# A change to a kernel

A Trainium2 kernel in raw Bass. Each change is traced through the code before it is run; then its result is given, and at the end why.

## The inputs

From the reference program:

~~~python
D_MODEL = 1024
BATCH = 1
SEQ = 512
DEPTH = 1
D_MIX = D_MODEL
D_REC = D_MIX // 2
D_ATT = D_MIX - D_REC
N_LRU_BLOCKS = 8
LRU_BLOCK = D_REC // N_LRU_BLOCKS
LRU_C = 8.0
CONV_WIDTH = 4
HEAD_DIM = 64
N_HEADS = D_ATT // HEAD_DIM
DILATED_PATTERNS = ((128, 1), (512, 4), (2048, 16))
ROPE_THETA = 10000.0
NORM_EPS = 1e-6
NEG_INF = -1e30
D_IN_PROJ = 2 * D_REC + 4 * D_ATT
SPLIT_IDX = (D_REC, 2 * D_REC, 2 * D_REC + D_ATT, 2 * D_REC + 2 * D_ATT, 2 * D_REC + 3 * D_ATT)
GRID_W = 64
CTX_LEN = 256
N_BRANCH = 3
BRANCH_WIDTH = D_MODEL // 2
POOL_WINDOWS = (2, 4, 8, 16)
POOL_GROUPS = len(POOL_WINDOWS)
POOL_GROUP_DIM = BRANCH_WIDTH // POOL_GROUPS
DIFF_HEAD_DIM = 64
DIFF_HEADS = BRANCH_WIDTH // (2 * DIFF_HEAD_DIM)
DIFF_V_DIM = 2 * DIFF_HEAD_DIM
DIFF_QK_WIDTH = DIFF_HEADS * 2 * DIFF_HEAD_DIM
DIFF_V_WIDTH = DIFF_HEADS * DIFF_V_DIM
ROPE_AXIS_FREQS = DIFF_HEAD_DIM // 4
Q_BLOCK = 128
RWKV_HEAD = 64
RWKV_HEADS = BRANCH_WIDTH // RWKV_HEAD
DECAY_LORA = 64
def setup_inputs(seed=0):
    out = dict(first_inputs(seed))
    for name, value in second_inputs(seed + 1).items():
        if name != "x":
            out[name + "_2"] = value
    return out
def setup_inputs(seed=0):
    import zlib
    import numpy as np
    out = dict(_drawn_inputs(seed))
    spreads = {}
    factors = {'conv_b': 3.531,
     'b_rg_a': 8.0,
     'b_rg_x': 8.0,
     'norm1_g_2': 4.24,
     'norm2_g_2': 3.234,
     'pool_scale_2': 3.405,
     'q_norm_g_2': 8.0,
     'k_norm_g_2': 8.0,
     'lambda_qk_2': 4.548,
     'subln_g_2': 27.596,
     'decay_w2_2': 6.55,
     'aaa_a0_2': 2.711,
     'aaa_a2_2': 3.628,
     'k_k_2': 22.417,
     'k_a_2': 3.399,
     'gn_w_2': 43.028,
     'gn_b_2': 64.0}
    for name, (base, spread) in spreads.items():
        noise = np.random.default_rng([zlib.crc32(name.encode()), seed]).standard_normal(out[name].shape)
        drawn = base * np.exp(spread * noise) if base else spread * noise
        out[name] = jnp.asarray(drawn.astype(out[name].dtype))
    for name, factor in factors.items():
        out[name] = (out[name] * factor).astype(out[name].dtype)
    return out
~~~

## The kernel

This version passes the check below. Parts that the changes do not touch are left out, as marked.

~~~python
import math
from contextlib import ExitStack
import numpy as np
import concourse.bass as bass
from concourse import mybir
F = mybir.dt.float32
I32 = mybir.dt.int32
U32 = mybir.dt.uint32
ALU = mybir.AluOpType
ACT = mybir.ActivationFunctionType
AX = mybir.AxisListType.X
D = 1024
S = 512
# ... lines 14 to 19 left out
EPS = 1e-6
# ... lines 21 to 35 left out
CONST_SPEC = [
    ("ident", 128), ("ones", 128), ("blk64", 128), ("perm1", 128), ("perm2", 128), ("tri", 128),
# ... lines 38 to 58 left out
class Count:
    def __init__(self, sem):
        self.sem, self.n, self.at = sem, 0, {}
    def up(self, *name):
        self.n += 16
        self.at[name] = self.n
        return self.sem, 16
    def __getitem__(self, name):
        return self.sem, self.at.get(name if isinstance(name, tuple) else (name,), 0)
class Line:
    def __init__(self, sem, chain):
        self.sem, self.chain, self.at = sem, chain, {}
# ... lines 71 to 73 left out
    def wait_ge(self, *tokens):
        for sem, value in tokens:
            if value > self.seen.get(id(sem), 0):
                self.seen[id(sem)] = value
                self.e.wait_ge(sem, value)
    def then_inc(self, *name):
        if not self.chain:
            self.ins.then_inc(self.sem, 1)
            self.n += 1
        assert self.dry or self.at[name] == self.n, name
        assert not self.dry or name not in self.at, name
        self.at[name] = self.n
        return self
    def mark(self, *name):
        self.at[name] = self.n
    def last(self):
        return self.sem, self.n
    def __getitem__(self, name):
        name = name if isinstance(name, tuple) else (name,)
        return self.sem, self.at.get(name, 0) if self.dry else self.at[name]
# ... lines 94 to 112 left out
    def tt(self, out, a, b, op):
        self.begins()
        return self.ends(self.e.tensor_tensor(out, a, b, op))
    def ts(self, out, a, s1, s2, op0, op1=None):
        self.begins()
        if s2 is None:
            return self.ends(self.e.tensor_scalar(out, a, s1, None, op0))
        return self.ends(self.e.tensor_scalar(out, a, s1, s2, op0, op1))
    def stt(self, out, a, s, b, op0, op1):
        self.begins()
        return self.ends(self.e.scalar_tensor_tensor(out=out, in0=a, scalar=s, in1=b, op0=op0, op1=op1))
# ... lines 124 to 126 left out
    def rec(self, out, a):
        self.begins()
        return self.ends(self.e.reciprocal(out, a))
# ... lines 130 to 132 left out
    def red(self, out, a, op, negate=None):
        self.begins()
        return self.ends(self.e.tensor_reduce(out, a, AX, op, negate=negate))
# ... lines 136 to 150 left out
    def act(self, out, a, func, **kw):
        self.begins()
        return self.ends(self.e.activation(out, a, func, **kw))
    def mm(self, out, lhs, rhs, start, stop):
        return self.ends(self.e.matmul(out, lhs, rhs, start=start, stop=stop))
    def tr(self, out, a, ident):
        return self.ends(self.e.transpose(out, a, ident))
# ... lines 158 to 163 left out
    def take(self, ring, *name):
        i = self.turn.get(ring, 0)
        self.turn[ring] = i + 1
        banks = ring[i % len(ring)]
        banks = banks if isinstance(banks, tuple) else (banks,)
        tokens = [t for b in banks if self.who[b] is not None for t in self.freed.get(self.who[b], ())]
        for b in banks:
            self.who[b] = name
        if len(banks) == 1:
            self.place[name] = self.tile[:, banks[0], :]
        else:
            self.place[name] = self.tile[:, banks[0]:banks[-1] + 1, :].rearrange("p a b -> p (a b)")
        return tokens
    def __getitem__(self, name):
        return self.place[name if isinstance(name, tuple) else (name,)]
    def free(self, token, *name):
        self.freed[name] = (token,)
# ... lines 181 to 195 left out
    def get(self, w, dt=None, **dims):
        a = self.t[:, self.top:self.top + w]
        self.top += w
        assert self.top <= self.n, (self.top, self.n)
        if dt is not None:
            a = a.bitcast(dt)
        if dims:
            names = " ".join(dims)
            a = a.rearrange(f"p ({names}) -> p {names}", **dims)
        return a
def bc(ap, n):
    return ap.unsqueeze(2).broadcast_to([128, ap.shape[1], n])
def bm(ap, n):
    return ap.unsqueeze(1).broadcast_to([128, n, ap.shape[1]])
ALL8 = (0, 1, 2, 3, 4, 5, 6, 7)
MBANK = (7,)
GBANK = (5,)
BRBANK = (0, 1, 3, 4, 5, 7)
LBANK = (0, 1, 2, 3, 4, 5, 6)
# ... lines 215 to 224 stand in the diff
        self.bufs, self.counts = bufs, counts
        self.slot = {c: n % len(bufs) for n, c in enumerate(order)}
        self.before = {c: order[n - len(bufs)] for n, c in enumerate(order) if n >= len(bufs)}
    def buf(self, c):
        return self.bufs[self.slot[c]]
    def count(self, c):
        return self.counts[self.slot[c]]
    def landed(self, c):
        return self.count(c)["w", c]
MAIN_CHUNKS = [0, 1, 2, 3, 6, 7, 8, 9, 10, 11, 4, 5, *range(14, 24), 12, 13, 24, 25, *range(26, 34), *range(40, 45)]
# ... lines 235 to 272 left out
def steps(text):
    for s in text.split():
        name, at = (s.split(".") + [""])[:2]
        yield (name, *map(int, at), *[0] * (3 - len(at)))
def build(nc, T_):
# ... lines 278 to 292 left out
    with ctx:
        A_ = ctx.enter_context(nc.sbuf_tensor("arena", [128, NCOL], F))
        PSUM = ctx.enter_context(nc.psum_tensor("psum", [128, 8, 512], F))
        def sem(n):
            return ctx.enter_context(nc.semaphore(n))
        T, V, A, G, Y = Line(sem("s_pe"), False), Line(sem("s_dve"), True), Line(sem("s_act"), True), \
            Line(sem("s_pool"), True), Line(sem("s_sp"), False)
        ps = Psum(PSUM)
# ... lines 301 to 304 left out
        d_par, d_cst, d_x, d_bias, d_lnc, d_pos, d_wbd, d_na = [
            dma(n) for n in ("par", "cst", "x", "bias", "lnc", "pos", "wbd", "na")]
        d_mod = [dma(f"mod{i}") for i in range(3)]
        d_g1, d_n1, d_n3, d_tb, d_xd, d_br, d_rw, d_gn = [
            dma(n) for n in ("g1", "n1", "n3", "tb", "xd", "br", "rw", "gn")]
# ... lines 310 to 319 left out
        ar = Arena(A_, NCOL - 4096)
# ... lines 321 to 324 left out
        C = {n: cst[:, a:b] for n, (a, b) in CONSTS.items()}
        P = {n: par[:, a:b] for n, (a, b) in COLS.items()}
        ident, ones = C["ident"], C["ones"]
        mark0 = ar.top
        X, HT = ar.get(4096, t=4, d=1024), ar.get(4096, k=8, s=512)
# ... lines 330 to 332 left out
        bias = ar.get(14 * 128)
# ... lines 334 to 356 left out
        ar.top = base + 2048
# ... lines 358 to 361 left out
        PW, lqb, SUB = ar.get(512, g=4, d=128), ar.get(256), ar.get(512)
        mark3 = ar.top
        PP = ar.get(4 * 528, m=4, s=528)
        pt = [ar.get(528) for _ in range(2)]
        B0 = ar.get(2048, m=4, s=512)
        QD, KD, VD = ar.get(2048, m=4, s=512), ar.get(3072, m=4, s=768), ar.get(3072, t=6, s=512)
        tmd = [ar.get(512) for _ in range(4)]
        B1, st2 = ar.get(2048, m=4, s=512), ar.get(64)
        Pm2 = [ar.get(768) for _ in range(2)]
# ... lines 371 to 377 stand in the diff
        YS = ar.get(2048, t=4, s=512)
        W2, A2, G2 = ar.get(512), ar.get(512), ar.get(512)
        mk_top = ar.top
        MK = ar.get(NMASK)
        IRK, COEF, STG, ka1 = ar.get(32, m=4, h=8), ar.get(32, t=4, h=8), ar.get(64), ar.get(4)
        MM = {n: MK[:, a:b] for n, (a, b) in MASKS.items()}
        mark4 = ar.top
        PR, vt, kt = [ar.get(772) for _ in range(2)], [ar.get(768) for _ in range(2)], [ar.get(768) for _ in range(2)]
        m01 = ar.get(16)
        ar.top = mark4
# ... lines 388 to 426 left out
        c4 = lambda n: slice(128 * n, 128 * n + 128)
# ... lines 428 to 431 left out
        ar.top = b01_top
# ... lines 433 to 436 left out
        ar.top = mark2 + 10240
# ... lines 438 to 460 left out
        ar.top = mark2 + 4096
        ht3 = [ar.get(1024) for _ in range(2)]
        tt_ = [ar.get(512) for _ in range(2)]
        ar.top = mark2 + 8192
# ... lines 465 to 467 left out
        ar.top = keep
# ... lines 469 to 478 left out
        ar.top = mark2 + 7168
# ... lines 480 to 505 left out
        def modulation_columns(j):
            T.wait_ge(A["mr", j], d_cst["cst"], *ps.take(ALL8, "mc", j))
            T.tr(ps["mc", j][:, 0:128], mrow[j % 3], ident)
            T.then_inc("mc", j)
        def turn8(name, n, h, ring):
            for half in range(2):
                T.wait_ge(*ps.take(ring, name, n, half))
                b = ps[name, n, half]
                for q in range(4):
                    T.tr(b[:, c4(q)], h[:, c4(4 * half + q)], ident)
                T.then_inc(name, n, half)
        def turn8_act(name, n, dst, i):
            A.wait_ge(T[name, n, 0])
            A.act(dst[:, 0:4, c4(i)], q4(ps[name, n, 0]), ACT.Copy).then_inc(name, n, 0)
# ... lines 520 to 542 left out
        def pre_scalar():
            def row(j):
# ... lines 545 to 547 left out
                A.act(mrow[j % 3], ps["mr", j][:, 0:128], ACT.Copy).then_inc("mr", j)
# ... lines 549 to 552 left out
            for i in range(4):
                A.act(sq1, X[:, i, :], ACT.Square, accum_out=small1[:, i:i + 1])
            A.wait_ge(V["eps"])
            A.act(small1[:, 12:16], small1[:, 0:4], ACT.Sqrt, bias=eps[:, 0:1], scale=1.0 / D).then_inc("sq1")
# ... lines 557 to 562 left out
            for j in (2, 3):
# ... lines 564 to 566 left out
                for k in (4 * j - 7, 4 * j - 5):
                    A.act(HT[:, k, :], HT[:, k, :], ACT.Identity, scale=mods[:, 8 + k:9 + k], bias=mods[:, k:k + 1])
                A.then_inc("ht", j)
        def pre_vector():
# ... lines 571 to 575 left out
            V.zero(eps[:, 0:1], value=EPS)
# ... lines 577 to 583 left out
            V.rec(small1[:, 24:28], small1[:, 12:16])
# ... lines 585 to 591 left out
            for j in (2, 3):
                columns(j)
                o = mods[:, 4 * j:4 * j + 4]
                V.stt(o, o, 1.0, P["npre"][:, 4 * j - 8:4 * j - 4], ALU.add, ALU.mult).then_inc("gmod", j)
# ... lines 596 to 630 left out
        def proj1_scalar():
            for t, (c, m) in enumerate(PROJ1):
                if t == 1:
# ... lines 634 to 637 left out
                    A.act(lw[2], lw[1], ACT.Exp).then_inc("lw2")
# ... lines 639 to 641 left out
                if c == 6:
                    A.act(XA[:, m, 4:516], b, ACT.Copy).then_inc("xa", m)
# ... lines 644 to 646 left out
                elif c == 10:
                    A.wait_ge(V["yan"])
                    A.act(VN[:, m, :], b, ACT.Copy).then_inc("v1", m)
# ... lines 650 to 653 left out
        def proj1_vector():
# ... lines 655 to 677 left out
            for c in (c1, c2, c3):
                V.stt(ang, rk, -c, ang, ALU.mult, ALU.add)
# ... lines 680 to 710 left out
        def ada_vector(j):
            V.wait_ge(T["w", ada_chunk(j)], d_bias["bias"])
# ... lines 713 to 716 left out
            V.tt(mrow[j % 3], ps["ada", j][:, 0:128], bias[:, c4(j - 4)], ALU.add).then_inc("ada", j)
# ... lines 718 to 728 left out
        def lru_gpsimd():
            G.dma(nbb, T_["norm_att"].partition_broadcast(128), d_na.up("na"))
            G.dma(bias, T_["bias"], d_bias.up("bias"))
# ... lines 732 to 751 left out
        def lru_scalar(t):
            m = t - 1
            if 0 <= m < 4:
                r_, i_, a_, s_ = lru_sets[m]
                for j, (bn, dst) in enumerate((("b_a", r_), ("b_x", i_))):
                    A.wait_ge(T["gate", m, j])
                    A.act(dst, ps["gate", m, j], ACT.Sigmoid, bias=P[bn][:, m:m + 1])
                    ps.free(A.last(), "gate", m, j)
                A.wait_ge(V["lw"])
                A.act(a_, r_, ACT.Exp, scale=lw[7][:, m:m + 1])
                A.act(s_, r_, ACT.Tanh, scale=lw[6][:, m:m + 1]).then_inc("th", m)
            m = t - 2
            if 0 <= m < 4:
                s_ = lru_sets[m][3]
                A.wait_ge(V["ms", m])
                A.act(s_, s_, ACT.Sqrt).then_inc("ms", m)
            if t == 8:
                A.wait_ge(V["ya", 3])
                for m in range(4):
                    A.act(squares[m], XC[:, m, :], ACT.Square).then_inc("rsq", m)
            if t == 10:
                A.wait_ge(T["rs"])
                A.act(norm, ps["rs"], ACT.Sqrt, bias=eps[:, 0:1], scale=1.0 / 512).then_inc("rsr")
                ps.free(A.last(), "rs")
        def lru_start_vector():
            V.wait_ge(A["lw2"])
            V.ts(lw[3], lw[2], 2.0, None, ALU.add)
            V.rec(lw[3], lw[3])
# ... lines 780 to 785 left out
            V.stt(lw[5], lw[5], 2.0, lw[2], ALU.mult, ALU.mult)
            V.stt(lw[5], lw[0], 0.0, lw[5], ALU.max, ALU.add)
            V.ts(lw[6], lw[5], 8.0, None, ALU.mult)
            V.ts(lw[7], lw[5], -8.0, None, ALU.mult).then_inc("lw")
        def lru_vector(t):
            cw = P["conv_w"]
            if t < 4:
# ... lines 793 to 795 left out
                for k in (1, 2, 3):
                    V.stt(xc, XA[:, t, 1 + k:513 + k], cw[:, 4 * k + t:4 * k + t + 1], xc, ALU.mult, ALU.add)
                V.then_inc("xc", t)
            m = t - 2
            if 0 <= m < 4:
# ... lines 801 to 803 left out
                V.rec(r_, r_)
                V.stt(s_, s_, 2.0, r_, ALU.mult, ALU.mult).then_inc("ms", m)
# ... lines 806 to 813 left out
            if t == 11:
                V.wait_ge(A["rsr"])
                V.rec(norm, norm)
                for m in range(4):
                    V.stt(XC[:, m, :], XC[:, m, :], P["norm_rec"][:, m:m + 1], norm, ALU.mult, ALU.mult)
                V.then_inc("yan")
        IT1 = [(i, h) for i in range(4) for h in range(8)]
        def att_tensor():
# ... lines 822 to 829 left out
            for x in range(len(IT1) + 3):
                if x + 1 < len(IT1):
                    scores(x + 1)
                if 0 <= x - 2 < len(IT1):
                    i, h = IT1[x - 2]
                    T.wait_ge(A["p1", x - 2], *ps.take(ABANK, "pt1", x - 2))
                    for j in range(i + 1):
                        T.tr(ps["pt1", x - 2][:, c4(j)], Pb[(x - 2) % 3][:, c4(j)], ident)
# ... lines 838 to 852 left out
        def att_gated_tensor(i):
            T.wait_ge(V["yb", i], *ps.take(ABANK if i < 3 else YTBANK, "yt", i))
            for q in range(4):
                T.tr(ps["yt", i][:, c4(q)], YB[i % 2][:, c4(q)], ident)
            T.then_inc("yt", i)
        def att_scalar():
            for x in range(len(IT1) + 3):
                if x < len(IT1):
# ... lines 861 to 866 left out
                    A.act(Pb[x % 3][:, 0:n], Sb[x % 3][:, 0:n], ACT.Exp, bias=st1[:, 56 + x % 3:57 + x % 3],
                          accum_out=st1[:, a:a + 1]).then_inc("p1", x)
                if 0 <= x - 2 < len(IT1):
# ... lines 870 to 873 left out
                    A.act(PTb[(x - 2) % 2][:, 0:n], ps["pt1", x - 2][:, 0:n], ACT.Copy).then_inc("pt1", x - 2)
                    ps.free(A.last(), "pt1", x - 2)
                if x in (11, 19, 27, 34):
                    i = (x - 11) // 8 if x < 34 else 3
                    A.wait_ge(V["yg", i])
                    A.act(sqj, YB[i % 2], ACT.Square, accum_out=st1[:, 40 + i:41 + i])
                if x in (12, 20, 28, 34):
                    i = (x - 12) // 8 if x < 34 else 3
                    A.act(st1[:, 44 + i:45 + i], st1[:, 40 + i:41 + i], ACT.Sqrt, bias=eps[:, 0:1],
                          scale=1.0 / 512).then_inc("yr", i)
# ... lines 884 to 887 left out
        def att_vector():
            V.wait_ge(d_lnc["lnc"], d_na["na"])
            for x in range(len(IT1) + 3):
                if x % 3 == 0 and x:
                    ada_vector(x // 3 + 3)
                if x < len(IT1):
# ... lines 894 to 898 left out
                    V.stt(s[:, 0:n], ps["s1", x][:, 0:n], 0.125, LNC[:, o:o + n], ALU.mult, ALU.add)
                    ps.free(V.last(), "s1", x)
                    V.red(st1[:, 56 + x % 3:57 + x % 3], s[:, 0:n], ALU.max, negate=True).then_inc("m1", x)
                if x % 8 == 0 and x > 15:
                    att_gated_vector((x - 16) // 8)
                if 0 <= x - 3 < len(IT1) and IT1[x - 3][1] == 7:
# ... lines 905 to 907 left out
                    V.rec(ri, st1[:, 8 + 8 * (i % 2):16 + 8 * (i % 2)])
# ... lines 909 to 911 left out
                    V.tt(y.rearrange("p (h d) -> p h d", h=8), b.rearrange("p (h d) -> p h d", h=8), bc(ri, 64), ALU.mult)
# ... lines 913 to 915 left out
                if x in (14, 22, 30, 34):
# ... lines 917 to 919 left out
                    V.rec(st1[:, 48 + i:49 + i], st1[:, 44 + i:45 + i])
                    V.stt(y, y, st1[:, 48 + i:49 + i], nbb, ALU.mult, ALU.mult).then_inc("yb", i)
# ... lines 922 to 969 left out
        def out1_scalar():
            def rms(x, n):
                A.act(sq2, x, ACT.Square, accum_out=nst[:, n:n + 1])
                A.act(nst[:, 16 + n:17 + n], nst[:, n:n + 1], ACT.Sqrt, bias=eps[:, 0:1], scale=1.0 / D).then_inc("nst", n)
            A.wait_ge(T["pv1", 31], V["yb", 3])
            for i in range(4):
# ... lines 976 to 980 left out
                A.act(msb[i % 2][:, 0:512], ps["mix", i, 0], ACT.Copy).then_inc("mix", i)
# ... lines 982 to 991 left out
        def out1_vector():
            def normed(x, n, g, b):
                h, k = ht2[NORMS.index(n) % 2], NORMS.index(n)
                V.wait_ge(A["nst", n])
                V.rec(nst[:, 32 + n:33 + n], nst[:, 16 + n:17 + n])
                if k > 1:
                    V.wait_ge(T["f2", NORMS[k - 2], 1])
                V.stt(h, x, nst[:, 32 + n:33 + n], g, ALU.mult, ALU.mult)
# ... lines 1000 to 1002 left out
            for i in range(4):
# ... lines 1004 to 1012 left out
                V.rec(nst[:, 40 + i:41 + i], nst[:, 24 + i:25 + i])
                V.stt(mx, mx, nst[:, 40 + i:41 + i], G1, ALU.mult, ALU.mult)
                V.tt(X[:, i, :], X[:, i, :], mx, ALU.add).then_inc("x1", i)
                if i == 0:
                    V.wait_ge(d_n1["n1"], d_n3["gs1"])
                    V.stt(gs1, gs1, 1.0, n1, ALU.add, ALU.mult)
                    V.stt(gsc, gsc, 1.0, n1, ALU.add, ALU.mult)
# ... lines 1020 to 1031 left out
        raw_of = {"q": lambda m: tmd[2 * (m % 2)], "k": lambda m: tmd[2 * (m % 2)], "kc": lambda m: KD[:, m, 0:256]}
        sq_of = {"q": lambda m: tmd[2 * (m % 2) + 1], "k": lambda m: tmd[2 * (m % 2) + 1],
                 "kc": lambda m: tmd[2 * (m % 2)][:, 0:256]}
# ... lines 1035 to 1038 left out
        def proj2_gpsimd():
# ... lines 1040 to 1042 left out
            G.dma(SUB, T_["subln"].partition_broadcast(128), d_tb.up("sub"))
# ... lines 1044 to 1046 left out
        def proj2_tensor():
# ... lines 1048 to 1051 left out
            def normed(n, m):
                yield
                w = wide(n)
                T.wait_ge(A["sq", n, m], *ps.take(ALL8, "bs", n, m))
# ... lines 1056 to 1080 left out
        def proj2_scalar():
            def normed(n, m):
# ... lines 1083 to 1088 left out
                A.act(sq_of[n](m), ps["p2", n, m][:, 0:w], ACT.Square).then_inc("sq", n, m)
                yield
                A.wait_ge(T["bs", n, m])
                A.act(sq_of[n](m), ps["bs", n, m][:, 0:w], ACT.Sqrt, bias=eps[:, 0:1], scale=1.0 / 64).then_inc("rt", n, m)
# ... lines 1093 to 1095 left out
            for n, m in TILES2:
                if n == "pool":
                    A.wait_ge(T["p2", n, m], V["pz"])
                    A.act(PP[:, m, 8:520], ps["p2", n, m], ACT.Copy).then_inc("pool", m)
                    ps.free(A.last(), "p2", n, m)
                    late.step()
                    if m == 3:
                        A.wait_ge(V["lq"])
                        A.act(small[:, 42:44], small[:, 40:42], ACT.Exp).then_inc("lq")
                elif n == "v":
                    A.wait_ge(T["p2", n, m])
                    A.act(VD[:, m, :], ps["p2", n, m], ACT.Copy).then_inc("v2", m)
# ... lines 1108 to 1113 left out
        def proj2_vector():
# ... lines 1115 to 1133 left out
            def normed(n, m):
                w, raw, sq = wide(n), raw_of[n](m), sq_of[n](m)
                yield
                V.wait_ge(A["rt", n, m])
                V.rec(sq, sq)
                V.stt(raw, ps["p2", n, m][:, 0:w], P["qn" if n == "q" else "kn"], sq, ALU.mult, ALU.mult).then_inc("nrm", n, m)
# ... lines 1140 to 1143 left out
                o = QD[:, m, :] if n == "q" else KD[:, m, 256:768]
                V.tt(o, raw, RP["cos2"], ALU.mult)
                V.wait_ge(T["rot2", n, m])
                V.tt(sq, ps["rot2", n, m], RP["sin2"], ALU.mult)
                ps.free(V.last(), "rot2", n, m)
                V.tt(o, o, sq, ALU.add).then_inc("qk", n, m)
# ... lines 1150 to 1152 left out
            for n, m in TILES2:
# ... lines 1154 to 1157 left out
                if (n, m) == ("pool", 3):
# ... lines 1159 to 1162 left out
                    V.red(small[:, 40:41], lqb[:, 0:64], ALU.add)
                    V.red(small[:, 41:42], lqb[:, 128:192], ALU.add).then_inc("lq")
                    V.wait_ge(A["lq"])
                    V.tt(lamc, small[:, 42:43], small[:, 43:44], ALU.subtract)
                    V.ts(lamc, lamc, 0.8 - 0.6 * math.exp(0.0), None, ALU.add)
            late.drain()
            V.mark("end2")
        IT2 = [(i, h) for i in range(4) for h in range(4)]
        NX = len(IT2)
        LAM1 = 1.0 - (0.8 - 0.6 * math.exp(0.0))
# ... lines 1173 to 1184 stand in the diff
                    T.wait_ge(W.landed(30), *ps.take(FBANK, "p3", fi))
                for k in ks:
                    T.mm(ps["p3", fi], wk(30)[:, k, c4(fi)], hl(k), k == 0, k == 7)
                if ks[-1] == 7:
                    T.then_inc("p3", fi)
            T.wait_ge(V["end2"], A["end2"])
# ... lines 1191 to 1261 stand in the diff
                V.wait_ge(T["tb", i])
                V.cp(B1[:, :, c4(i)], q4(ps["tb", i])).then_inc("b1", i)
                ps.free(V.last(), "tb", i)
            for x in range(NX + 5):
                if x < NX:
                    o = 4 * (x % 2)
                    for mp in range(2):
# ... lines 1269 to 1275 stand in the diff
                    V.wait_ge(A["e2", x - 1, 1])
                    V.rec(rc, st2[:, 8 + o:9 + o])
                    V.stt(rc, sum0(*IT2[x - 1]), lamc, rc, ALU.mult, ALU.mult)
# ... lines 1279 to 1298 stand in the diff
        has_c = lambda fi: fi not in (0, 1, 2, 3, 14)
        end3 = lambda: (T["end3"], V["end3"], A["end3"], d_br["b1"], d_xd["x"])
        GJ = [(n, m) for n in range(3) for m in range(8)]
        def gate_load(i):
            n, m, h_ = i // 16, i // 2 % 8, i % 2
            if i > 2:
                Y.wait_ge(T["gw", i - 3])
            src = T_["w"][34 + 2 * n + m // 4, :, 1024 * (m % 4) + 512 * h_:1024 * (m % 4) + 512 * h_ + 512]
            Y.dma(GP3[i % 3].rearrange("p k n -> p (k n)"), src, d_gw[i % 3].up(i))
# ... lines 1308 to 1318 left out
        def proj3_tensor():
            def values(fi):
                for hf in range(2):
                    T.wait_ge(V["sh", fi], *ps.take(ALL8, "vt", fi, hf))
                    for q in range(4 - 2 * hf):
                        T.tr(ps["vt", fi, hf][:, c4(q)], vt[fi % 2][:, c4(4 * hf + q)], ident)
# ... lines 1325 to 1327 left out
            def keys(m):
# ... lines 1329 to 1334 left out
            for c, m, fi in TILES3:
# ... lines 1336 to 1350 left out
                if 4 <= fi < 8:
                    late.pend.append(keys(fi - 4))
# ... lines 1353 to 1356 left out
        def proj3_scalar():
            def values(fi):
                for hf in range(2):
                    n = 4 - 2 * hf
                    A.wait_ge(T["vt", fi, hf])
                    A.act(VR[:, 4 * hf:4 * hf + n, c4(fi - 8)], ps["vt", fi, hf][:, 0:n * 128].rearrange("p (q s) -> p q s", q=n),
                          ACT.Copy)
# ... lines 1364 to 1366 left out
            def keys(m):
                A.wait_ge(V["kk0", m])
                A.act(kt[m % 2], KK[:, m, :], ACT.Square).then_inc("kq", m)
                yield
                for hf, (o, n) in enumerate(((0, 512), (512, 256))):
                    A.wait_ge(T["kb", m, hf])
                    A.act(kt[m % 2][:, o:o + n], ps["kb", m, hf][:, 0:n], ACT.Sqrt, bias=eps[:, 2:3])
# ... lines 1374 to 1377 left out
            for c, m, fi in TILES3:
                if fi > 1:
                    A.wait_ge(V["sh", fi - 2])
                if has_c(fi):
                    A.wait_ge(T["p3c", fi])
                    A.act(PR[fi % 2][:, 1:257], ps["p3c", fi][:, 0:256], ACT.Copy)
# ... lines 1384 to 1386 left out
                A.act(PR[fi % 2][:, 258:770], ps["p3", fi], ACT.Copy).then_inc("p3", fi)
                ps.free(A.last(), "p3", fi)
                if 4 <= fi < 8:
                    g = keys(fi - 4)
# ... lines 1391 to 1399 left out
        def proj3_vector():
            def keys(m):
# ... lines 1402 to 1406 left out
                V.rec(q_, q_)
                V.tt(kc, kc, q_, ALU.mult)
            V.wait_ge(*end3())
            V.tt(IRK, C["ind"].rearrange("p (m h) -> p m h", m=4), bc(P["r_k"], 8), ALU.mult)
# ... lines 1411 to 1417 left out
            for c, m, fi in TILES3:
# ... lines 1419 to 1433 left out
                for dst, o, n in ((dl, 258, 512), (dc, 1, 256)):
                    if dst is not None:
                        V.ts(dst, pr[:, o:o + n], m01[:, fi:fi + 1], None, ALU.mult)
                        V.stt(dst, pr[:, o - 1:o - 1 + n], P["mu0"][:, fi:fi + 1], dst, ALU.mult, ALU.add)
                        V.stt(dst, pr[:, o + 1:o + 1 + n], P["mu1"][:, fi:fi + 1], dst, ALU.mult, ALU.add)
                V.then_inc("sh", fi)
                g = keys(fi - 4)
# ... lines 1441 to 1460 left out
        def gate_scalar(j):
# ... lines 1462 to 1465 left out
            A.act(GO, ps["gt", n, m], ACT.Copy).then_inc("gt", n, m)
# ... lines 1467 to 1469 left out
        rows = lambda i: slice(64 * i, 64 * i + 64)
        h8 = lambda a: a.rearrange("p (h n) -> p h n", h=8)
        cut = lambda i: slice(32 * i, 32 * i + 32)
# ... lines 1473 to 1486 left out
        def finish_tensor(c, ring, n):
# ... lines 1488 to 1495 left out
            for q in range(4):
                T.tr(ps["ft", c][:, c4(q)], YS[:, i, c4(q)], ident)
            T.then_inc("ft", c)
            yield
        def finish_scalar(c, st, n):
# ... lines 1501 to 1503 left out
            A.act(st[:, 16:24], st[:, 8:16], ACT.Sqrt, bias=eps[:, 1:2], scale=1.0 / 64).then_inc("fr", c)
# ... lines 1505 to 1507 left out
            A.act(B2[:, :, c4(c - 2)], q4(ps["ft", c]), ACT.Copy).then_inc("b2", c)
            ps.free(A.last(), "ft", c)
            yield
        def finish_vector(d, n, c, q_, st, y_done):
            i = c - 2
            y = YS[:, i, :]
            y3, y4, q3 = [a.rearrange("p (h d) -> p h d", h=n_) for a, n_ in ((y, 8), (y, 4), (q_, 8))]
            V.wait_ge(T["wa", 0, 5, 1], T["wa", 1, 5, 1])
            V.red(st[:, 0:8], y3, ALU.add)
            V.ts(st[:, 0:8], st[:, 0:8], 1.0 / 64, None, ALU.mult)
            V.tt(y3, y3, bc(st[:, 0:8], 64), ALU.subtract)
# ... lines 1519 to 1521 left out
            V.red(st[:, 8:16], q3, ALU.add).then_inc("fv", c)
            yield
            V.wait_ge(A["fr", c])
            V.rec(st[:, 24:32], st[:, 16:24])
            V.tt(y3, y3, bc(st[:, 24:32], 64), ALU.mult)
            V.wait_ge(d_gn["gn_b_2"])
            V.tt(y4, y4, GW, ALU.mult)
            yield
            V.tt(y4, y4, GBi, ALU.add)
            V.tt(q3, VR[:, c, :].rearrange("p (h d) -> p h d", h=8), bc(COEF[:, i, :], 64), ALU.mult)
# ... lines 1532 to 1538 left out
        def rec_tensor(step, d, n, h_, fin):
# ... lines 1540 to 1562 left out
            elif step in ("kn0", "kn1"):
                j = int(step[2])
                T.wait_ge(V["kb%d" % j, d, n], *ps.take(ring, "kn", d, n, j))
                for m in range(4):
                    T.tr(ps["kn", d, n, j][:, c4(m)], B.KB[:, j, m, :], ident)
# ... lines 1568 to 1611 left out
            elif step == "a":
                p, b = B.halves[h_], ps["x0", d, n, h_]
                T.wait_ge(T["gv", d, n, h_], V["mp", d, 2 * n + h_])
# ... lines 1615 to 1638 left out
            elif step == "y":
                if lat(d, n):
                    T.wait_ge(*ps.take(B.ybank, "y", d, n))
                    b, kept = ps["y", d, n], [B.MP[(2 * n + B.halves[p]) % 4] for p in range(2)]
                    for m in range(4):
# ... lines 1644 to 1646 left out
                        for q in range(2):
                            h, hs = 2 * m + q, slice(128 * m + 64 * q, 128 * m + 64 * q + 64)
# ... lines 1649 to 1666 left out
        def rec_scalar(step, d, n, h_, fin):
            B, c = recs[d], recs[d].order[n]
            if step in ("w", "p1"):
# ... lines 1670 to 1675 left out
                for m in range(4):
                    A.act(dst[:, m, :], ps["wa", d, n, k][:, c4(m)], ACT.Sigmoid, bias=P[b0][:, 4 * d + m:4 * d + m + 1])
                A.then_inc("wa", d, n, k)
                ps.free(A.last(), "wa", d, n, k)
            elif step == "p2":
                A.wait_ge(V["ls", d, n])
                for m in range(4):
                    A.act(B.e2[:, m, :], B.ag[:, m, :], ACT.Identity, scale=P["k_a"][:, m:m + 1], bias=ka1[:, m:m + 1])
                A.then_inc("e2a", d, n)
                if n:
                    A.wait_ge(V["ar", d, n - 1], V["kb0", d, n - 1])
                    if n > 2:
                        A.wait_ge(V["mp", d, 2 * n - 4])
                L8, own_ = B.L.rearrange("p m (c t) -> p (m c) t", c=2), B.Lr[:, :, 1 - d:65 - d]
                A.act(own_, L8, ACT.Exp, scale=-KAPPA)
                A.act(B.ex, B.L, ACT.Exp, scale=KAPPA)
                A.act(B.DD[n % 3].rearrange("p m c -> p (m c)").unsqueeze(2), B.Lr[:, :, 64 * (1 - d):64 * (1 - d) + 1],
                      ACT.Copy).then_inc("e", d, n)
            elif step == "kn":
                for j in range(2):
# ... lines 1696 to 1700 left out
                    A.act(B.KNB[n % 2][:, j, :], ps["kn", d, n, j], ACT.Copy).then_inc("kn", d, n, j)
                    ps.free(A.last(), "kn", d, n, j)
            elif step in ("a", "s"):
# ... lines 1704 to 1712 left out
                for q in range(2):
                    A.act(out[rows(p), q], m4(ps["x0", d, n, h_][rows(p ^ q), 0:256]), ACT.Copy)
                A.then_inc(nm, d, n, h_)
            elif step == "y":
                if lat(d, n) and not second(n):
                    A.wait_ge(T["y", d, n])
                    A.act(YS[:, c - 2, :], ps["y", d, n], ACT.Copy).then_inc("y", c)
# ... lines 1720 to 1751 left out
        def rec_vector(step, d, n, h_, fin):
# ... lines 1753 to 1755 left out
            if step == "ls":
                L, sig, back = flat(B.L), flat(B.sig), slice(None, None, (1, -1)[d])
# ... lines 1758 to 1761 left out
            elif step == "p2":
# ... lines 1763 to 1765 left out
                V.stt(B.ag, B.ag, -1.0, B.part(2, n, c), ALU.mult, ALU.mult)
# ... lines 1767 to 1840 left out
            elif step == "a":
                if (n, h_) == (0, 0):
                    V.wait_ge(G["z", d])
                    V.zero(B.MP[0]).then_inc("mp", d, 0)
            elif step == "m":
# ... lines 1846 to 1849 left out
                if i < 12:
                    V.tt(B.MP[i % 4], m4(ps["x0", d, n, h_][:, 256:512]), B.MP[(i - 1) % 4], ALU.add)
                    ps.free(V.last(), "x0", d, n, h_)
                    V.tt(B.MP[i % 4], B.MP[i % 4], bc(B.DD[n % 3][:, :, B.halves[h_]], 64), ALU.mult).then_inc("mp", d, i)
# ... lines 1854 to 1924 left out
        def merge_vector(last):
            V.wait_ge(*rend(0), *rend(1))
            for j, (n, m) in enumerate(GJ):
                if (n, m) == (2, 0):
# ... lines 1929 to 1937 left out
                    V.stt(GC, GC, 1.0, P["n2c"], ALU.add, ALU.mult)
                    V.cp(SHB, bc(SHC, 128))
                    V.tt(WG, WRT, bc(GC, 36), ALU.mult).then_inc("wg")
# ... lines 1941 to 1956 left out
        def route_tensor():
# ... lines 1958 to 1962 left out
            def out(i, hf, part):
                if part == 0:
                    T.wait_ge(W.landed(43 + hf), *ps.take(SIX, "ow", i, hf))
                for k in range(4 * part, 4 * part + 4):
                    T.mm(ps["ow", i, hf], MG[:, k, c4(i)], wk(43 + hf)[:, k, :], k == 0, k == 7)
                if part:
                    T.then_inc("ow", i, hf)
                    if i == 3:
                        T.mark("w", 43 + hf)
            def turned(i, half):
                T.wait_ge(V["x2", i, half], *ps.take(SIX, "f4", i, half))
                for q in range(4):
                    T.tr(ps["f4", i, half][:, c4(q)], X[:, i, c4(4 * half + q)], ident)
# ... lines 1976 to 2046 left out
        def route_scalar():
            ss = small
            def turned(i, half):
                A.wait_ge(T["f4", i, half])
                A.act(HT[:, 4 * half:4 * half + 4, c4(i)], q4(ps["f4", i, half]), ACT.Copy).then_inc("f4", i, half)
                ps.free(A.last(), "f4", i, half)
            def square(i, hf):
# ... lines 2054 to 2056 left out
                A.act(ht3[i % 2][:, 512 * hf:512 * hf + 512], X[:, i, 512 * hf:512 * hf + 512], ACT.Square, scale=1.0 / 32,
                      accum_out=ss[:, 4 * hf + i:4 * hf + i + 1])
            def rows(i):
                A.wait_ge(V["sb", i])
                for j in range(2):
                    A.act(at_row(i, j), C["place128"], ACT.Identity, scale=Q12[:, i, j:j + 1], bias=P12[:, i, j:j + 1])
                A.then_inc("ar", i)
            A.wait_ge(T["br36"])
            A.act(BR, ps["br36"][:, 0:36], ACT.Copy).then_inc("br36")
            ps.free(A.last(), "br36")
            for i in range(4):
# ... lines 2068 to 2072 left out
                A.then_inc("sq", i)
                turned(i, 1)
                A.wait_ge(V["sm", i])
                A.act(ss[:, 12 + i:13 + i], ss[:, 8 + i:9 + i], ACT.Sqrt).then_inc("ss", i)
                A.wait_ge(V["rs", i])
                A.act(ht3[i % 2], X[:, i, :], ACT.Copy, scale=ss[:, 16 + i:17 + i]).then_inc("h3", i)
            rows(3)
        def gating_scalar():
            A.wait_ge(V["gex"])
            A.act(gex, gex, ACT.Exp).then_inc("gex")
            A.wait_ge(V["dif"])
            A.act(exd, dif, ACT.Exp).then_inc("exd")
# ... lines 2085 to 2093 left out
        def route_vector():
            ss = small
            def out(i, hf):
                xs = X[:, i, hf * 512:(hf + 1) * 512]
                V.wait_ge(T["ow", i, hf])
                V.tt(tt_[hf], ps["ow", i, hf], rowA[:, hf * 512:(hf + 1) * 512], ALU.mult)
                ps.free(V.last(), "ow", i, hf)
                V.wait_ge(d_xb["x"])
                V.tt(xs, xs, tt_[hf], ALU.add).then_inc("x2", i, hf)
            def norm(i):
                V.wait_ge(A["sq", i])
                V.stt(ss[:, 8 + i:9 + i], ss[:, i:i + 1], EPS, ss[:, 4 + i:5 + i], ALU.add, ALU.add).then_inc("sm", i)
                V.wait_ge(A["ss", i])
                V.rec(ss[:, 16 + i:17 + i], ss[:, 12 + i:13 + i]).then_inc("rs", i)
            def group(i):
                V.wait_ge(T["rt", i], A["br36"])
                V.stt(GP[:, i, 0:4], ps["rt", i][:, 0:4], ss[:, 16 + i:17 + i], BR[:, 0:4], ALU.mult, ALU.add)
                V.stt(LG, ps["rt", i][:, 4:36], ss[:, 16 + i:17 + i], BR[:, 4:36], ALU.mult, ALU.add)
# ... lines 2112 to 2117 left out
            def expert(i):
# ... lines 2119 to 2127 left out
                V.stt(COL[:, i, :], H64[:, i, :], -NP / 2.0, EF[:, i, :], ALU.mult, ALU.add)
# ... lines 2129 to 2131 left out
            def place(i):
# ... lines 2133 to 2135 left out
                V.red(R12[:, i, :].unsqueeze(2), prod, ALU.add)
# ... lines 2137 to 2140 left out
                V.stt(P0[:, i, :], at_row(i, 1), M0[:, i, 1:2], P0[:, i, :], ALU.mult, ALU.add).then_inc("p0", i)
# ... lines 2142 to 2159 left out
        def gating_vector():
            V.ts(pg.unsqueeze(2), GM[:, :, 0:1], -1.0, None, ALU.mult)
            V.tt(gex, GP[:, :, 0:4], bc(pg, 4), ALU.add).then_inc("gex")
# ... lines 2163 to 2326 left out
        def experts_tensor(T, V, A, ps, W_, xg, n, over_slots=lambda p: None):
# ... lines 2328 to 2345 left out
        def experts_vector(T, V, A, ps, n, first, yo, over_slots=iter(()), gating=lambda: None):
# ... lines 2347 to 2381 left out
        def experts_scalar(T, V, A, ps, n, gating=lambda: None):
# ... lines 2383 to 2390 left out
            def back(p):
# ... lines 2392 to 2394 left out
                A.act(ACT_T, q4(ps["eb", p]), ACT.Copy).then_inc("act", p)
# ... lines 2396 to 2613 left out
def chunks(i):
# ... lines 2615 to 2621 left out
    at = 0
# ... lines 2623 to 2659 left out
def constants():
# ... lines 2661 to 2667 left out
    s2 = (p // 32) * 32 + (p % 32 + 16) % 32
# ... lines 2669 to 2693 left out
        before = (t < s) if d == 0 else (t > s)
# ... lines 2695 to 2747 left out
~~~

## The check

Each version is built for the chip and then run in the instruction-level simulator with its race detector on. The run must end, and the outputs must be finite and agree with the reference within bounds. A version can fail by a data race, a semaphore race, a deadlock, NaN or inf, wrong values, a read of memory that it has not written, or a refusal by the build. The simulator fills memory that was never written with NaN and refuses most reads of bytes that still belong to an earlier tile. The race detector takes semaphore waits and drains, with what follows from them, as order. Queue order serves between TensorE's matmuls and transposes, except in the row-tile case below; on another engine it does not order a compute instruction's write after an earlier compute instruction's read, whatever the distance. It also counts as data races, when nothing orders them, two engines on one PSUM bank and 32-partition quadrant, reads included; two matmuls from different row tiles of one tiling mode into one bank and quadrant; and two Pool instructions in which different Q7 cores both read or both write the same 16 partitions, the cores being counted from each operand's start partition. A wait on an engine's compute instruction covers its earlier compute instructions. Most reads of SBUF or PSUM bytes last written under another tensor's name are refused, padding included.

## Change 1, to the kernel above

~~~diff
--- before.py
+++ after.py
@@ -215,10 +215,10 @@
 ABANK = (1, 2, 3, 4, 0)
 OBANK = (5, 6)
 YTBANK = (2,)
-SPAIR = ((0, 1), (2, 3))
-TPAIR = ((4, 5),)
-YBANK = (6,)
-XBANK = (7,)
+STRIO = ((0, 1, 2), (3, 4, 5))
+TBANK = (6,)
+YBANK = (7,)
+XBANK = (2, 3, 4, 5)
 FBANK = (0, 1)
 class Stream:
     def __init__(self, bufs, counts, order):
@@ -371,7 +371,8 @@
         over = Arena(A_, mark3 + 4 * 528 + 2 * 528 + 2048, mark3)
         Pm = [[over.get(768) for _ in range(2)] for _ in range(2)] + [Pm2]
         AT = [over.get(768) for _ in range(2)]
-        ATN = [tmd[0], tmd[1]]
+        ATN = [tmd[0], tmd[1], tmd[3], ar.get(512)]
+        st4 = ar.get(64)
         ar.top = mark2
         R, K, VR = ar.get(2048, m=4, s=512), ar.get(3072, m=4, s=768), ar.get(3072, t=6, s=512)
         WL, AL, SG, KK = ar.get(768), ar.get(768), ar.get(512), ar.get(3072, m=4, s=768)
@@ -1173,12 +1174,12 @@
         def diff_gpsimd():
             G.wait_ge(V["b1", 3])
             G.dma(brd[1], B1.rearrange("p m s -> p (m s)"), d_br.up("b1"))
-        sum0 = lambda i, h: st2[:, 44 + 4 * (i % 2) + h:45 + 4 * (i % 2) + h]
+        sum0 = lambda i, h: st4[:, 16 + 4 * i + h:17 + 4 * i + h]
         def diff_tensor():
             def out(i):
                 T.wait_ge(V["yd", i], *ps.take(XBANK, "tb", i))
                 for q in range(4):
-                    T.tr(ps["tb", i][:, c4(q)], ATN[i % 2][:, c4(q)], ident)
+                    T.tr(ps["tb", i][:, c4(q)], ATN[i][:, c4(q)], ident)
                 T.then_inc("tb", i)
             def entry(fi, ks):
                 if ks[0] == 0:
@@ -1191,71 +1192,78 @@
             for x in range(NX + 3):
                 if x < NX:
                     i, h = IT2[x]
-                    for mp in range(2):
-                        T.wait_ge(*ps.take(SPAIR, "s2", x, mp))
-                        b, r = ps["s2", x, mp], slice(64 * mp, 64 * mp + 64)
-                        T.mm(b[:, 0:512], QD[r, h, c4(i)], KD[r, h, 0:512], True, True)
-                        T.mm(b[:, 512:768], QD[r, h, c4(i)], KD[r, h, 512:768], True, True).then_inc("s2", x, mp)
+                    T.wait_ge(*ps.take(STRIO, "s2", x))
+                    for mp, at, keys in ((0, 0, slice(0, 512)), (1, 768, slice(0, 256)), (1, 1024, slice(256, 768)), (0, 512, slice(512, 768))):
+                        r = slice(64 * mp, 64 * mp + 64)
+                        if at == 512:
+                            T.wait_ge(T["low", x])
+                        T.mm(ps["s2", x][:, at:at + keys.stop - keys.start], QD[r, h, c4(i)], KD[r, h, keys], True, True)
+                        if at == 768:
+                            T.then_inc("low", x)
+                        if keys.stop == 768:
+                            T.then_inc("s2", x, mp)
                 if 0 <= x - 2 < NX:
-                    T.wait_ge(V["mix2", x - 2], *ps.take(TPAIR, "pt2", x - 2))
-                    for j in range(6):
-                        T.tr(ps["pt2", x - 2][:, c4(j)], Pm[(x - 2) % 3][0][:, c4(j)], ident)
-                    T.then_inc("pt2", x - 2)
+                    T.wait_ge(V["mix2", x - 2], *ps.take(TBANK, "ptl", x - 2))
+                    for j in range(3):
+                        T.tr(ps["ptl", x - 2][:, c4(j)], Pm[(x - 2) % 3][0][:, c4(j)], ident)
+                    T.then_inc("ptl", x - 2)
                 if 0 <= x - 3 < NX:
                     i, h = IT2[x - 3]
                     if h == 0:
                         T.wait_ge(*ps.take(YBANK, "o2", i))
-                    T.wait_ge(A["pt2", x - 3])
+                    T.wait_ge(A["pth", x - 3])
                     for j in range(6):
                         T.mm(ps["o2", i][:, c4(h)], AT[(x - 3) % 2][:, c4(j)], VD[:, j, c4(h)], j == 0, j == 5)
                     T.then_inc("pv2", x - 3)
-                if x % 4 == 1 and x >= 9:
-                    out((x - 9) // 4)
+                if 0 <= x - 2 < NX:
+                    T.wait_ge(*ps.take(TBANK, "pth", x - 2))
+                    for j in range(3, 6):
+                        T.tr(ps["pth", x - 2][:, c4(j - 3)], Pm[(x - 2) % 3][0][:, c4(j)], ident)
+                    T.then_inc("pth", x - 2)
+                if NX <= x < NX + 2:
+                    out(x - NX)
                 if x > NX:
                     entry(0, range(0, 4) if x == NX + 1 else range(4, 8))
             entry(1, range(8))
+            out(2)
             out(3)
             T.mark("end3")
         def diff_scalar():
             A.wait_ge(T["end2"], V["end2"], d_br["b0"])
             for x in range(NX + 4):
+                if 0 <= x - 2 < NX:
+                    A.wait_ge(T["ptl", x - 2])
+                    if x > 3:
+                        A.wait_ge(T["pv2", x - 4])
+                    A.act(AT[(x - 2) % 2][:, 0:384], ps["ptl", x - 2][:, 0:384], ACT.Copy)
+                    ps.free(A.last(), "ptl", x - 2)
                 if x < NX:
                     o, i = 4 * (x % 2), IT2[x][0]
                     for mp in range(2):
                         total = (sum0(*IT2[x]), st2[:, 8 + o:9 + o])[mp]
-                        A.wait_ge(V["m2", x, mp])
+                        A.wait_ge(V["m2", x, 1])
                         if x > 2:
-                            A.wait_ge(T["pt2", x - 3])
-                        if IT2[x][1] == 0 and i > 1:
-                            A.wait_ge(V["yv", i - 2])
-                        A.act(Pm[x % 3][mp], ps["s2", x, mp][:, 0:768], ACT.Exp, bias=st2[:, o + mp:o + mp + 1],
+                            A.wait_ge(T["pth", x - 3])
+                        A.act(Pm[x % 3][mp], ps["s2", x][:, 768 * mp:768 * mp + 768], ACT.Exp, bias=st2[:, o + mp:o + mp + 1],
                               accum_out=total).then_inc("e2", x, mp)
-                        ps.free(A.last(), "s2", x, mp)
+                    ps.free(A.last(), "s2", x)
                 if 0 <= x - 2 < NX:
-                    A.wait_ge(T["pt2", x - 2])
-                    if x > 3:
-                        A.wait_ge(T["pv2", x - 4])
-                    A.act(AT[(x - 2) % 2], ps["pt2", x - 2][:, 0:768], ACT.Copy).then_inc("pt2", x - 2)
-                    ps.free(A.last(), "pt2", x - 2)
+                    A.wait_ge(T["pth", x - 2])
+                    A.act(AT[(x - 2) % 2][:, 384:768], ps["pth", x - 2][:, 0:384], ACT.Copy).then_inc("pth", x - 2)
+                    ps.free(A.last(), "pth", x - 2)
                 if 0 <= x - 3 < NX and IT2[x - 3][1] == 3:
                     i = IT2[x - 3][0]
-                    y, sq = ATN[i % 2], tmd[2]
+                    y, sq = ATN[i], tmd[2]
                     A.wait_ge(T["pv2", x - 3])
-                    if i > 0:
-                        A.wait_ge(V["yv", i - 1])
-                    if i > 1:
-                        A.wait_ge(T["tb", i - 2])
                     A.act(y, ps["o2", i], ACT.Copy)
                     ps.free(A.last(), "o2", i)
                     for q in range(4):
-                        A.act(sq[:, c4(q)], y[:, c4(q)], ACT.Square, accum_out=st2[:, 32 + q:33 + q])
+                        A.act(sq[:, c4(q)], y[:, c4(q)], ACT.Square, accum_out=st4[:, 4 * i + q:4 * i + q + 1])
                     A.mark("y2", i)
-                if 0 <= x - 4 < NX and IT2[x - 4][1] == 3:
+                if x - 4 in (7, 15):
                     i = IT2[x - 4][0]
                     A.wait_ge(V["yv", i])
-                    if i > 0:
-                        A.wait_ge(V["yd", i - 1])
-                    A.act(st2[:, 36:40], st2[:, 52:56], ACT.Sqrt, scale=1.0 / 128).then_inc("yd", i)
+                    A.act(st4[:, 44 + 4 * i:52 + 4 * i], st4[:, 28 + 4 * i:36 + 4 * i], ACT.Sqrt, scale=1.0 / 128).then_inc("yd", i)
             A.mark("end3")
         def diff_vector():
             def out(i):
@@ -1269,7 +1277,7 @@
                         V.wait_ge(T["s2", x, mp])
                         if x > 1:
                             V.wait_ge(A["e2", x - 2, mp])
-                        V.red(st2[:, o + mp:o + mp + 1], ps["s2", x, mp][:, 0:768], ALU.max, negate=True).then_inc("m2", x, mp)
+                        V.red(st2[:, o + mp:o + mp + 1], ps["s2", x][:, 768 * mp:768 * mp + 768], ALU.max, negate=True).then_inc("m2", x, mp)
                 if 0 <= x - 1 < NX:
                     o, p = 4 * ((x - 1) % 2), Pm[(x - 1) % 3]
                     rc = st2[:, 16 + o:17 + o]
@@ -1279,20 +1287,23 @@
                     V.stt(p[0], p[1], rc, p[0], ALU.mult, ALU.subtract).then_inc("mix2", x - 1)
                 if 0 <= x - 4 < NX and IT2[x - 4][1] == 3:
                     i = IT2[x - 4][0]
-                    s4 = st2[:, 44 + 4 * (i % 2):48 + 4 * (i % 2)]
+                    s4 = st4[:, 16 + 4 * i:20 + 4 * i]
                     V.wait_ge(A["y2", i])
                     V.tt(s4, s4, s4, ALU.mult)
-                    V.stt(st2[:, 52:56], s4, 128.0 * EPS, st2[:, 32:36], ALU.mult, ALU.add).then_inc("yv", i)
-                if 0 <= x - 5 < NX and IT2[x - 5][1] == 3:
+                    V.stt(st4[:, 32 + 4 * i:36 + 4 * i], s4, 128.0 * EPS, st4[:, 4 * i:4 * i + 4], ALU.mult, ALU.add).then_inc("yv", i)
+                if x - 5 in (7, 15):
                     i = IT2[x - 5][0]
-                    y = ATN[i % 2]
-                    y4 = y.rearrange("p (h d) -> p h d", h=4)
+                    r8 = st4[:, 44 + 4 * i:52 + 4 * i]
                     V.wait_ge(A["yd", i])
-                    V.rec(st2[:, 40:44], st2[:, 36:40])
-                    V.tt(y4, y4, bc(st2[:, 40:44], 128), ALU.mult)
-                    V.stt(y, y, -LAM1, SUB, ALU.mult, ALU.mult).then_inc("yd", i)
-                if x % 4 == 2 and x >= 10:
-                    out((x - 10) // 4)
+                    V.rec(r8, r8)
+                    for n in (i - 1, i):
+                        y = ATN[n]
+                        y4 = y.rearrange("p (h d) -> p h d", h=4)
+                        V.tt(y4, y4, bc(st4[:, 48 + 4 * n:52 + 4 * n], 128), ALU.mult)
+                        V.stt(y, y, -LAM1, SUB, ALU.mult, ALU.mult).then_inc("yd", n)
+                if NX < x < NX + 3:
+                    out(x - NX - 1)
+            out(2)
             out(3)
             V.mark("end3")
         TILES3 = [(30 + fi // 4, fi % 4, fi) for fi in range(15)]
~~~

### Trace

1. The hunks, in order.
- Rings: `STRIO` gives two triples, banks 0-2 and 3-5. `TBANK` is bank 6, `YBANK` bank 7, and `XBANK` cycles over 2, 3, 4, 5.
- Buffers: `ATN` becomes four tiles (tmd 0, 1, 3 and a new 512), and `st4` takes 64 new columns.
- `sum0` moves to `st4[16+4i+h]`, and `out` reads `ATN[i]`.
- `diff_tensor`: four score matmuls into one triple with a `"low"` wait; transposes split into `ptl` and `pth`; `out` moved to the end.
- `diff_scalar`: low copy first, exps wait for `V["m2", x, 1]`, high copy after; waits on `yv`, `tb` and `yd` removed; Sqrt done per pair.
- `diff_vector`: reductions on slices of the triple, `st4` arithmetic, `yd` per pair, `out` at x = 17 and 18 and twice at the end.

2. Score shapes. The triple has 1536 fp32 columns. The outputs are 0:512 (bank 0), 768:1024 (upper half of the second bank), 1024:1536 (third bank) and 512:768 (lower half of the second bank). No matmul crosses a bank. Map 0 occupies 0:768 in key order and map 1 occupies 768:1536 in key order, which are the slices that `V.red` and the exps read.

3. Do two row tiles meet in the second bank? Map 1 uses rows 64-127 and map 0 rows 0-63, and both write that bank. The order is: at=768, `T.then_inc("low", x)`, at=1024, then `T.wait_ge(T["low", x])`, at=512. The increment is on the at=768 matmul itself, so the wait means completion, and it was issued earlier, so the wait cannot stall forever. The other two banks each get one row tile per x. Across x, the `take` tokens wait for ScalarE's free. Each matmul carries at most one increment: at=768 has stop 256, so only `low`.

4. Does a second start in one bank harm the first? As the Trainium skill's PSUM page states, `first_mm` clears bits over the bank and not data. Neither output is accumulated again, so map 1's values stay.

5. Completion names. `("s2", x, 1)` gets a lower value than `("s2", x, 0)`. VectorE waits first for mp 0, the larger value, and so has all four matmuls before reading. Bank 1 is therefore not written by TensorE while VectorE reads it.

6. Do VectorE and ScalarE share the middle bank? The mp 0 exp would overlap the mp 1 reduction there. The line `A.wait_ge(V["m2", x, 1])` holds both exps until both reductions finish. Meanwhile VectorE's reductions for x+1 use the other triple. `ps.free(A.last(), "s2", x)` stands after both exps, so x+2 enters only afterwards. No collision remains.

7. Bank 6, middle trip x=8. T transposes `ptl` 6 after the free of `pth` 5 (A trip 7), runs pv2 5 after `A["pth", 5]`, then takes bank 6 again for `pth` 6 after the free of `ptl` 6, which A gives at the top of trip 8. That copy waits for `T["ptl", 6]` and `T["pv2", 4]` (T trip 7). Next, exp 8 waits for `m2` 8 and `T["pth", 5]`. Everything A needs precedes T's wait. First trip: A at x=0 and 1 only runs exps; at x=2 the low copy needs mix2 0, made by V at x=1 from e2 0. There is no cycle.

8. AT and Pm reuse. AT[(x-2)%2] is overwritten after `pv2` x-4; the high half follows that same wait. pv2 waits for `pth`, which follows both copies on A. Pm[x%3][0] is overwritten after `T["pth", x-3]`, the last reader. Pm[x%3][1] was read by mix2 x-3; T waited on that before ptl, so the order is transitive. The denominator `st2[8+o]` for x-2 is read by V in trip x-1, before m2 x, which A awaits.

9. Bank 7. `o2` i+1 begins at T trip 4i+7 and waits for the free after the copy in A trip 4i+6. That copy waits for pv2 4i+3, also of T trip 4i+6. This closes.

10. `st4` indices. Squares are 4i+q: 0-15. Sums: 16-31. `yv` writes 32+4i: 32-47. Sqrt at i=1 reads 32:40 and writes 48:56; at i=3 it reads 40:48 and writes 56:64. `bc(st4[:, 48+4n:52+4n])` gives 48, 52, 56, 60. No range overlaps, all are written before being read, and 64 is exactly enough. Waiting for `yv` 1 or 3 covers the earlier entry of the pair.

11. Do the removed waits matter? `yv` i-2 guarded the shared sums, `yv` i-1 the shared squares, `tb` i-2 the shared ATN, `yd` i-1 the shared root. Each now has its own columns or tile. The scratch `tmd[2]` is written only by A, whose later writes follow the chained instructions. tmd[3] was proj2's square tile; A starts after `T["end2"]` and `V["end2"]`. V scales ATN[n] after `A["yd", i]`, beyond A's squares.

12. Pair timing. x=11: A waits for yv 1, which V computes in trip 11 from y2 1 (A trip 10). V's earlier work there needs s2 11 and e2 10, both available. x=12: V waits for A's yd 1 and emits yd 0 and 1. Last pair: y2 3 in A trip 18, yv 3 in V trip 19, A's Sqrt in trip 19 (range ends at 19), V's yd 2 and 3 in trip 20 (the last of 21). T's out(2) comes after its loop, so it blocks nothing V needs: V's loop trips 17 and 18 wait only for tb 0 and tb 1, issued by T in trips 16 and 17.

13. Final banks. s2 14 holds banks 0-2 and s2 15 holds 3-5. out(0) takes 2, entry(0) 0, out(1) 3, entry(1) 1, out(2) 4, out(3) 5; every take carries the freeing token of the last holder. V reads bank 2 for tb 0 while T writes 3 or 0, all different banks. VectorE copies all four to B1, and `b1` 3 still precedes `G.dma`.

14. Space and overlay. The new 576 columns follow Pm2, reaching mark3+19680 with mark3+19104 before. The growth is 2304 bytes per partition, and the total cannot be formed since NCOL is not printed. The later layout's MK starts at mark2+16896. Whether any load reaches the new columns before end3 is in left-out lines. The printed `proj3_vector` waits for `end3`, so no conflict shows there.

15. Other names. No printed line still uses `SPAIR`, `TPAIR` or `pt2`, nor an `A["yd"]` of even index. Operands are ordinary: ScalarE and VectorE read PSUM and write SBUF.

16. Weighing: the riskiest new access is the map 0 matmul sharing a bank with map 1, closed by `T.wait_ge(T["low", x])`; the shared bank's readers are closed by waiting for `m2` of map 1. The unseen use of the new columns is the remaining doubt. The forecast is a pass.

Verdict before the run: it passes the check (chance of passing: 83 in 100).

### Result

The version passed the check. It also gave the right result on a Trainium2 chip.

## Why change 1 passed

A near version failed with a data race:

~~~text
PsumBankConflict: PSUM bank conflict (core 0): Activation READ(psum) and the earlier DVE READ(psum) both use PSUM bank 1, partitions 0-31, and nothing orders them: the earlier instruction is DVE instruction #380 and engine Activation is only synchronized with DVE instructions through #379.
Prior Instruction I-11193 : DVE TensorReduce wait:S[s_dve]>=379 out=[dt.float32@arena_set+45877:[[57024, 128], [1, 1]]] in=[dt.float32@psum_set+768:[[4096, 128], [1, 768]]] op=AluOpType.max axis=AxisListType.X negate=True  update:S[s_dve]++1
[cut]
~~~

From that version to this one:

~~~diff
--- before.py
+++ after.py
@@ -1221,9 +1221,10 @@
                         T.tr(ps["pth", x - 2][:, c4(j - 3)], Pm[(x - 2) % 3][0][:, c4(j)], ident)
                     T.then_inc("pth", x - 2)
-                if x >= NX:
+                if NX <= x < NX + 2:
                     out(x - NX)
                 if x > NX:
                     entry(0, range(0, 4) if x == NX + 1 else range(4, 8))
             entry(1, range(8))
+            out(2)
             out(3)
             T.mark("end3")
@@ -1241,5 +1242,5 @@
                     for mp in range(2):
                         total = (sum0(*IT2[x]), st2[:, 8 + o:9 + o])[mp]
-                        A.wait_ge(V["m2", x, mp])
+                        A.wait_ge(V["m2", x, 1])
                         if x > 2:
                             A.wait_ge(T["pth", x - 3])
@@ -1301,6 +1302,7 @@
                         V.tt(y4, y4, bc(st4[:, 48 + 4 * n:52 + 4 * n], 128), ALU.mult)
                         V.stt(y, y, -LAM1, SUB, ALU.mult, ALU.mult).then_inc("yd", n)
-                if NX < x < NX + 4:
+                if NX < x < NX + 3:
                     out(x - NX - 1)
+            out(2)
             out(3)
             V.mark("end3")
~~~

The weakest place is the middle bank of each score triple. `(0, 512, slice(512, 768))` puts the tail of map 0 there and `(1, 768, slice(0, 256))` the head of map 1, so both maps' readers touch it. The map 0 exp reads columns 0:768 and VectorE's map 1 reduction reads 768:1536; they share no column but share the bank.

The near version had `A.wait_ge(V["m2", x, mp])`. With mp 0 that covers only the first reduction. Its message fits: the DVE TensorReduce #380 reads `psum_set+768` with 768 columns, the map 1 slice, while Activation is synchronized only through #379, the map 0 reduction before it. The Activation is the map 0 exp: of the ScalarE instructions in `diff_scalar` that read bank 1, it alone waits only for the map 0 reduction. `A.wait_ge(V["m2", x, 1])` makes both exps wait for the second reduction.

The deciding rule is in the Trainium skill's PSUM page and in the message: two engines may not use one bank and quadrant unordered, two reads included. The page reports wrong data on chip for such reads.

On the writing side, `T.wait_ge(T["low", x])` separates the two row tiles in that bank, and `ps.free(A.last(), "s2", x)` after both exps holds back the next user. A version without `low` is not run here.

The trace in hindsight. The forecast was right. Step 6 decided it: it named the mp 0 exp against the mp 1 reduction in the middle bank and closed it with `A.wait_ge(V["m2", x, 1])`, exactly the line the near version lacks. Step 3 closed the row-tile risk. Step 14 rested on left-out lines for NCOL and for later loads into the 576 new columns; the build and the passing check settle that doubt for this version.

To carry over. When two score maps are packed so that they share a PSUM bank, check that the first reader on one engine waits for the other engine's last read of that bank, even if the columns are disjoint. Check also that writes from different row tiles of one tiling mode into one quadrant of it are separated by a completion wait or an explicit drain.
